# A change to a kernel

A Trainium2 kernel in raw Bass. Each change is traced through the code before it is run; then its result is given, and at the end why.

## The inputs

From the reference program:

~~~python
D_MODEL = 2048
BATCH = 1
SEQ = 256
DEPTH = 1
D_CONV = 512
N_CONV_GROUPS = 4
D_ATT = 1024
N_HEADS = 8
HEAD_DIM = 128
D_CFM = 512
N_CFM_GROUPS = 4
D_MIX = D_CONV + D_ATT + D_CFM
D_IN = 3 * D_CONV + 3 * D_ATT + 2 * D_CFM
SHORT_CONV_W = 3
CFM_CONV_W = 31
MOBA_BLOCK = 256
MOBA_TOPK = 3
Q_CHUNK = 64
N_GROUPS = 4
EXPERTS_PER_GROUP = 8
N_EXPERTS = N_GROUPS * EXPERTS_PER_GROUP
TOPK_IN_GROUP = 2
D_EXPERT = 512
ROW_BLOCK = 128
EPS = 1e-6
NEG = -1e30
kernel_name = 'hymba_parallel_conv_moba_conformer_hmoe'
_drawn_inputs = setup_inputs
def setup_inputs(seed: int = 0) -> dict:
    key = jax.random.key(seed)
    ks = jax.random.split(key, 20)
    L, D = DEPTH, D_MODEL
    def nrm(k, shape, scale):
        return jax.random.normal(k, shape, jnp.float32) * scale
    return {
        'x': nrm(ks[0], (BATCH, SEQ, D), 1.0),
        'norm1_g': 1.0 + nrm(ks[1], (L, D), 0.01),
        'w_in': nrm(ks[2], (L, D, D_IN), D ** -0.5),
        'conv_a_w': nrm(ks[3], (L, SHORT_CONV_W, D_CONV), SHORT_CONV_W ** -0.5),
        'conv_c_w': nrm(ks[4], (L, CFM_CONV_W, D_CFM), CFM_CONV_W ** -0.5),
        'conv_c_b': nrm(ks[5], (L, D_CFM), 0.01),
        'ln_c_g': 1.0 + nrm(ks[6], (L, D_CFM), 0.01),
        'ln_c_b': nrm(ks[7], (L, D_CFM), 0.01),
        'w_out': nrm(ks[8], (L, D_MIX, D), D_MIX ** -0.5),
        'norm2_g': 1.0 + nrm(ks[9], (L, D), 0.01),
        'router_g_w': nrm(ks[10], (L, D, N_GROUPS), D ** -0.5),
        'router_g_b': nrm(ks[11], (L, N_GROUPS), 0.01),
        'router_e_w': nrm(ks[12], (L, D, N_EXPERTS), D ** -0.5),
        'router_e_b': nrm(ks[13], (L, N_EXPERTS), 0.01),
        'w_gate': nrm(ks[14], (L, N_EXPERTS, D, D_EXPERT), D ** -0.5),
        'w_up': nrm(ks[15], (L, N_EXPERTS, D, D_EXPERT), D ** -0.5),
        'w_down': nrm(ks[16], (L, N_EXPERTS, D_EXPERT, D), D_EXPERT ** -0.5),
        'final_g': 1.0 + nrm(ks[17], (D,), 0.01),
    }
def setup_inputs(seed=0):
    import zlib
    import numpy as np
    out = dict(_drawn_inputs(seed))
    spreads = {}
    factors = {'norm1_g': 2.909,
     'conv_c_b': 3.441,
     'ln_c_g': 14.004,
     'ln_c_b': 49.054,
     'norm2_g': 3.218,
     'router_g_b': 8.883,
     'router_e_b': 19.693,
     'final_g': 180.779}
    for name, (base, spread) in spreads.items():
        noise = np.random.default_rng([zlib.crc32(name.encode()), seed]).standard_normal(out[name].shape)
        drawn = base * np.exp(spread * noise) if base else spread * noise
        out[name] = __import__('jax').numpy.asarray(drawn.astype(out[name].dtype))
    for name, factor in factors.items():
        out[name] = (out[name] * factor).astype(out[name].dtype)
    return out
~~~

## The kernel

This version passes the check below. Parts that the changes do not touch are left out, as marked.

~~~python
from contextlib import ExitStack
import concourse.bass as bass
from concourse import mybir
ALU = mybir.AluOpType
ACT = mybir.ActivationFunctionType
AX = mybir.AxisListType
F32 = mybir.dt.float32
F32R = mybir.dt.float32r
I32 = mybir.dt.int32
U32 = mybir.dt.uint32
P = 128
S = 256
T = S // P
D = 2048
C = D // P
NB = 512
J = NB // P
# ... lines 18 to 21 left out
E = GROUPS * PER_GROUP
SLOTS = 2 * S
W_ROWS = 64
OVER = SLOTS // W_ROWS - 1
HD = D // 2
# ... lines 27 to 29 left out
CW = C * NB // STAGES
MASKED = -3.0e33
COL_BG, COL_CG, COL_XV, COL_Q, COL_K, COL_V, COL_A, COL_GATE = 0, 512, 1024, 1536, 2560, 3584, 4608, 5120
FIRST_BLOCKS = [COL_A, COL_GATE, COL_CG, COL_XV, COL_BG]
N_FIRST = len(FIRST_BLOCKS)
# ... lines 35 to 48 stand in the diff
        def sem(name):
            return ctx.enter_context(nc.semaphore(name))
        x_tok = sb("x_tok", [P, T, D])
# ... lines 52 to 56 left out
        pick = sb("pick", [P, T, SLOTS], F32R)
        chosen = sb("chosen", [P, 3, T, E])
        starts = sb("starts", [P, E + OVER + 1])
        counts = sb("counts", [P, E + OVER])
# ... lines 61 to 67 left out
        ring = [sb(f"ring{k}", [P, PIECE]) for k in range(PIECES)]
        spare = sb("spare", [P, 2 * CW])
        ZC = S + TAPS_A - 1
# ... lines 71 to 78 left out
        zone_u = sb("zone_u", [P, max(Z0 + J * ZC, (C + 1) * SLOTS)])
        def u3(at, a_, b_, pat="p (a b) -> p a b"):
# ... lines 81 to 83 left out
        h_tok_c = zone_u[:, 0:T * D].rearrange("p (t k c) -> p t c k", t=T, c=C)
        h2T = u3(T * D, C, S)
        par = zone_u[0:N_PAR, T * D:T * D + NB]
        rg = zone_u[:, T * D + NB:T * D + NB + C * GROUPS]
        re = zone_u[:, T * D + 2 * NB:T * D + 2 * NB + C * E]
        qT, kT = u3(Q0, HALF_HEADS, S), u3(K0, HALF_HEADS, S)
        v_tok = u3(V0, T, NB)
        cvT, tmpT = u3(CV0, J, S), u3(TMP0, J, S)
        sqT = u3(TMP0, J, S)
        hcT, zT = u3(HC0, J, HCW), u3(Z0, J, ZC)
        logits = u3(TMP0, HALF_HEADS, SOFT)
        x_sorted = u3(0, C, SLOTS)
# ... lines 96 to 101 stand in the diff
        before = sb("before", [P, P])
        g1 = sb("g1", [P, C])
        g2 = sb("g2", [P, C])
        rbias = sb("rbias", [GROUPS + E, 1])
        small = sb("small", [P, 72])
        lg = sb("lg", [P, T, GROUPS + E])
        r4 = sb("r4", [P, 4, T, GROUPS])
        r8 = sb("r8", [P, 6, T, PER_GROUP])
        sq_parts = r8[:, 5, :, 0:D // NB]
# ... lines 111 to 127 stand in the diff
        silu_g = sb("silu_g", [P, NB])
        hidden = sb("hidden", [W_ROWS, NB])
        final_w = sb("final_w", [P, D])
# ... lines 131 to 133 left out
        bank = [ctx.enter_context(nc.psum_tensor(f"bank{i}", [P, NB], F32)) for i in range(8)]
# ... lines 135 to 139 left out
        lo_made = sem("lo_made")
        used = sem("used")
        consts = sem("consts")
# ... lines 143 to 175 left out
        y_act = sem("y_act")
# ... lines 177 to 204 left out
        tables_ready = sem("tables_ready")
        piece_loaded = [sem(f"piece_loaded{k}") for k in range(PIECES)]
        in_used = sem("in_used")
        down_used = sem("down_used")
        win_ready = sem("win_ready")
        silu_done = sem("silu_done")
        hidden_ready = sem("hidden_ready")
        turn_started = sem("turn_started")
# ... lines 213 to 227 stand in the diff
        def col(i, n=1):
            return small[:, i:i + n]
        SS, MS, RT_, RSTD = col(0, 2), col(2, 2), col(4, 2), col(6, 2)
        NMAX, ESUM, ERCP, MAX = (small[:, 8 * i:8 * i + 8] for i in range(1, 5))
        GM, GS, GR, PGRP, KM4 = (col(20 + 2 * i, 2) for i in range(5))
        EM, ES, ER, Q1, Q2, KM8 = (col(30 + 2 * i, 2) for i in range(6))
# ... lines 234 to 243 stand in the diff
        def chunk(n):
            return n + 1
        def columns(w, c0):
            return [w[:, m * CM:(m + 1) * CM, bass.ds(c0, NB)] for m in range(STAGES)]
# ... lines 248 to 255 stand in the diff
                    sp.wait_ge(lo_made, chunk(4 * b + (m - 4)))
                dst = stage[m][:, :]
                if len(src.shape) == 3:
                    dst = dst.rearrange("p (c n) -> p c n", c=CM)
                sp.dma_start(dst, src).then_inc(w_loaded[m], 16)
        def split_hi(act, b, br, m):
            act.wait_ge(w_loaded[m], b * 16 + 16)
            if not (isinstance(b, int) and 4 * b + m < PARTS):
                act.wait_ge(used, chunk(4 * b + (m - PARTS)))
            nc.scalar.activation(w_hi[(br + m) % PARTS][:, :], stage[m][:, :], ACT.Copy).then_inc(hi_made, 1)
        def split_lo(dve, b, br, m):
            i = (br + m) % PARTS
            dve.wait_ge(hi_made, chunk(4 * b + m))
            nc.vector.tensor_tensor(w_lo[i][:, :], stage[m][:, :], w_hi[i][:, :].bitcast(F32),
# ... lines 270 to 278 stand in the diff
            for t in range(T):
                sp.dma_start(x_tok[:, t, :], a["x"][0, t * P:(t + 1) * P, :]).then_inc(x_loaded[t], 16)
            for row, src in ((R_WA, a["conv_a_w"][0]), (R_WC, a["conv_c_w"][0]), (R_CB, a["conv_c_b"]),
                             (R_LG, a["ln_c_g"]), (R_LB, a["ln_c_b"])):
                sp.dma_start(par[row:row + src.shape[0], :], src).then_inc(par_loaded, 16)
            sp.dma_start(g1[:, :], a["norm1_g"][0].rearrange("(p c) -> p c", c=C)).then_inc(par_loaded, 16)
            for n, c0 in enumerate(FIRST_BLOCKS):
                load(sp, n, columns(w_in, c0))
                if n == 0:
                    sp.dma_start(g2[:, :], a["norm2_g"][0].rearrange("(p c) -> p c", c=C)).then_inc(router_loaded, 16)
                    sp.dma_start(rg[:, :], a["router_g_w"][0].rearrange("(p c) g -> p (c g)", c=C)).then_inc(router_loaded, 16)
                    sp.dma_start(re[:, :], a["router_e_w"][0].rearrange("(p c) g -> p (c g)", c=C)).then_inc(router_loaded, 16)
                    sp.dma_start(rbias[0:GROUPS, :], a["router_g_b"].rearrange("o g -> g o")).then_inc(router_loaded, 16)
                    sp.dma_start(rbias[GROUPS:, :], a["router_e_b"].rearrange("o g -> g o")).then_inc(router_loaded, 16)
            with sp.Fori(0, N_HALVES) as f:
                for m, c0 in enumerate((COL_Q, COL_K, COL_V)):
# ... lines 295 to 332 stand in the diff
                with sp.Fori(E, E + OVER) as t:
                    e = sp.value_load(over_i[0:1, bass.ds(t - E, 1)], min_val=0, max_val=E - 1)
                    load_expert(t, e)
            for t in range(T):
                for i, half in enumerate(FINAL_HALVES):
                    sp.wait_ge(fin_ready, 2 * t + i + 1)
                    sp.dma_start(out[t * P:(t + 1) * P, half], x_tok[:, t, half]).then_inc(stored, 16)
            sp.wait_ge(stored, 16 * 2 * T)
        @block.gpsimd
        def _(pool):
            step = [0]
            def link(ins):
# ... lines 345 to 351 stand in the diff
            pool.affine_select(out=ident[:, :], in_=ident[:, :], compare_op=ALU.not_equal, fill=1.0,
                               base=0, pattern=[[-1, P]], channel_multiplier=1).then_inc(consts, 1)
            pool.iota(bias_d[:, 0:P], pattern=[[1, P]], base=0, channel_multiplier=-1,
                      allow_small_or_imprecise_dtypes=True)
            link(pool.iota(bias_d[:, P:3 * P], pattern=[[1, 2 * P]], base=-P, channel_multiplier=-1,
                           allow_small_or_imprecise_dtypes=True))
            pool.affine_select(out=bias_d[:, 0:P], in_=bias_d[:, 0:P], compare_op=ALU.is_ge, fill=MASKED,
                               base=0, pattern=[[-1, P]], channel_multiplier=1).then_inc(consts, 1)
            pool.affine_select(out=bias_d[:, P:3 * P], in_=bias_d[:, P:3 * P], compare_op=ALU.is_ge, fill=MASKED,
                               base=P, pattern=[[-1, 2 * P]], channel_multiplier=1).then_inc(consts, 1)
            link(pool.memset(before[:, :], 1.0))
            pool.affine_select(out=before[:, :], in_=before[:, :], compare_op=ALU.is_ge, fill=0.0,
# ... lines 364 to 371 stand in the diff
            pool.tensor_copy(rw[:, :, 0:GROUPS], rg.rearrange("p (c g) -> p c g", c=C)).then_inc(rw_ready, 1)
            pool.tensor_copy(rw[:, :, GROUPS:], re.rearrange("p (c g) -> p c g", c=C)).then_inc(rw_ready, 1)
            pool.wait_ge(rw_ready, 2)
# ... lines 375 to 405 stand in the diff
            def link(ins):
                step[0] += 1
                ins.then_inc(act_step, 1)
                act.wait_ge(act_step, step[0])
# ... lines 410 to 412 left out
            for t in range(T):
                act.wait_ge(x_loaded[t], 16)
                nc.scalar.activation(h_tok[:, t, :], x_tok[:, t, :], ACT.Square, accum_out=SS[:, t:t + 1]).then_inc(sum_sq, 1)
# ... lines 416 to 434 left out
            def a_out():
                act.wait_ge(pads, 2)
                act.wait_ge(used, chunk(3))
                for j in range(J):
                    nc.scalar.activation(hcT[:, j, TAPS_C - 1:HCW], bank[j][:, 0:S], ACT.Copy).then_inc(proj_act, 1)
            def gate_out():
                act.wait_ge(used, chunk(7))
                for j in range(J):
                    nc.scalar.activation(tmpT[:, j, :], bank[4 + j][:, 0:S], ACT.Sigmoid).then_inc(proj_act, 1)
            def cg_out():
                act.wait_ge(used, chunk(11))
                for j in range(J):
                    nc.scalar.activation(zT[:, j, TAPS_A - 1:ZC], bank[j][:, 0:S], ACT.Copy).then_inc(proj_act, 1)
# ... lines 448 to 451 left out
            for j in range(J):
                act.wait_ge(y_f32, j + 1)
                nc.scalar.activation(yT_hi[:, j, :], tmpT[:, j, :], ACT.Copy).then_inc(y_hi_made, 1)
            with act.Fori(0, N_HALVES) as f:
# ... lines 456 to 460 left out
                act.wait_ge(used, chunk(4 * b0 + 3))
                for j in range(J):
                    nc.scalar.activation(qT[:, j, :], bank[4 + j][:, 0:S], ACT.Copy, scale=float(P) ** -0.5).then_inc(proj_act, 1)
# ... lines 464 to 472 left out
                for h in range(HALF_HEADS):
                    act.wait_ge(neg_max, g + (h + 1))
                    for lo, hi, i in ((0, P, 2 * h), (P, 3 * P, 2 * h + 1)):
                        nc.scalar.activation(logits[:, h, lo:hi], logits[:, h, lo:hi], ACT.Exp, bias=NMAX[:, i:i + 1],
                                             accum_out=ESUM[:, i:i + 1]).then_inc(exps, 1)
                split_hi(act, b0 + 3, nb, 0)
                split_hi(act, b0 + 3, nb, 1)
                act.wait_ge(used, chunk(4 * b0 + 11))
                for t in range(T):
                    nc.scalar.activation(v_tok[:, t, :], bank[4 + t][:, :], ACT.Copy).then_inc(proj_act, 1)
                for h in range(HALF_HEADS):
                    act.wait_ge(probs_turned, g + (h + 1))
                    nc.scalar.activation(logits[:, h, :], bank[TURN_BANK[h]][:, 0:SOFT], ACT.Copy).then_inc(probsT_ready, 1)
                for h in range(HALF_HEADS):
                    act.wait_ge(att_out, g + (h + 1))
                    nc.scalar.activation(yT_hi[:, bass.ds(g + (J + h), 1), :].rearrange("p a s -> p (a s)"),
                                         bank[OUT_BANK[h]][:, 0:S], ACT.Copy).then_inc(y_hi_made, 1)
                split_hi(act, b0 + 3, nb, 2)
            for j in range(J):
                act.wait_ge(ln_centred, j + 1)
                nc.scalar.activation(sqT[:, j, :], cvT[:, j, :], ACT.Square).then_inc(ln_square, 1)
# ... lines 494 to 500 left out
            for j in range(J):
                act.wait_ge(ln_out, j + 1)
                nc.scalar.activation(yT_hi[:, 3 * J + j, :], cvT[:, j, :], ACT.Copy).then_inc(y_hi_made, 1)
            nc.scalar.activation(warm[:, :], warm[:, :], ACT.Sqrt)
            def squares(b):
                for t in range(T):
                    act.wait_ge(mixed_added, 2 * b + t + 1)
                    nc.scalar.activation(zone_u[:, (2 * b + t) * NB:(2 * b + t + 1) * NB], x_tok[:, t, b * NB:(b + 1) * NB],
                                         ACT.Square, accum_out=sq_parts[:, t, b:b + 1]).then_inc(sq_made, 1)
# ... lines 510 to 521 left out
            for t in range(T):
                act.wait_ge(h_ready, T + t + 1)
                act.wait_ge(used, chunk(4 * MOE_BLOCK0 - 1))
                nc.scalar.activation(h2_hi[:, t, :], h_tok[:, t, :], ACT.Copy).then_inc(h2_hi_made, 1)
# ... lines 526 to 530 left out
            nc.scalar.activation(cntT, bank[5][0:E, 0:P], ACT.Copy).then_inc(cnt_copied, 1)
            for c in range(1, C, 2):
                act.wait_ge(sorted_done, c + 1)
                nc.scalar.activation(x_sorted[:, c, :], bank[c % 4][:, :], ACT.Copy,
                                     scale=g2[:, c:c + 1]).then_inc(sorted_act, 1)
# ... lines 536 to 579 stand in the diff
            def link(ins):
                step[0] += 1
                ins.then_inc(dve_step, 1)
                dve.wait_ge(dve_step, step[0])
            V = nc.vector
            def rstd_of(n):
                dve.wait_ge(sum_sq, 2 * n)
                V.tensor_scalar(MS, SS, 1.0 / D, EPS, ALU.mult, ALU.add).then_inc(mean_sq, 1)
                dve.wait_ge(root, n)
                link(V.reciprocal(RSTD, RT_))
            dve.sem_inc(att_copied, HALF_HEADS)
            rstd_of(1)
            for t in range(T):
                V.tensor_scalar(h_tok[:, t, :], x_tok[:, t, :], RSTD[:, t:t + 1], None, ALU.mult).then_inc(h_ready, 1)
# ... lines 594 to 609 left out
            def gated(m):
# ... lines 611 to 617 left out
                for j in range(J):
                    V.tensor_scalar(cvT[:, j, :], hcT[:, j, 0:S], parT[:, j, R_WC:R_WC + 1],
                                    parT[:, j, R_CB:R_CB + 1], ALU.mult, ALU.add).then_inc(conv_tap, 1)
            def taps(first, last):
                with dve.Fori(first, last) as i:
                    for j in range(J):
                        dve.wait_ge(conv_tap, i * J + (j + 1 - J))
                        V.scalar_tensor_tensor(cvT[:, j, :], hcT[:, j, bass.ds(i, S)], parT[:, j, bass.ds(i + R_WC, 1)],
                                               cvT[:, j, :], ALU.mult, ALU.add).then_inc(conv_tap, 1)
# ... lines 627 to 631 left out
            def xv_out(m):
                if m == 1:
                    dve.wait_ge(used, chunk(4 * 3 + 3))
# ... lines 635 to 662 left out
            with dve.Fori(0, N_HALVES) as f:
# ... lines 664 to 701 left out
                for h in range(HALF_HEADS):
                    dve.wait_ge(y_hi_made, g + (J + h + 1))
                    at = bass.ds(g + (J + h), 1)
# ... lines 705 to 725 left out
            def add_mixed(b):
                dve.wait_ge(used, chunk(4 * (OUT_BLOCK0 + b) + 3))
                for t in range(T):
                    at = x_tok[:, t, b * NB:(b + 1) * NB]
# ... lines 730 to 745 left out
            V.tensor_scalar(logitsT, bank[5][0:GROUPS + E, 0:S], rbias[:, 0:1], None, ALU.add).then_inc(lt_copied, 1)
# ... lines 747 to 752 left out
            V.tensor_tensor(r4[:, 0], lgrp, spread(GM, GROUPS), ALU.subtract).then_inc(rt_in, 1)
# ... lines 754 to 770 left out
            V.tensor_tensor(r8[:, 0], r8[:, 2], spread(EM, PER_GROUP), ALU.subtract).then_inc(rt_in, 1)
# ... lines 772 to 791 left out
            V.tensor_tensor(chosen[:, 2], chosen[:, 0], chosen[:, 1], ALU.add).then_inc(chosen_ready, 1)
            for t in range(T):
                dve.wait_ge(h2_hi_made, t + 1)
                V.tensor_tensor(h2_lo[:, t, :], h_tok[:, t, :], h2_hi[:, t, :].bitcast(F32),
                                ALU.subtract).then_inc(h2_lo_made, 1)
            dve.wait_ge(pos_done, 1)
            posv = bank[4][:, 128:128 + T * E].rearrange("p (t e) -> p t e", t=T)
            for k in range(2):
                link(V.tensor_tensor(r32[:, k], chosen[:, k], posv, ALU.mult))
                link(V.tensor_reduce(SLOT[:, k * T:(k + 1) * T], r32[:, k], AX.X, ALU.add))
            dve.wait_ge(consts, CONSTS + 1)
            for t in range(T):
# ... lines 804 to 825 stand in the diff
                link(V.tensor_copy(start, starts[:, 0:E]))
                for i in range(OVER):
                    link(V.scalar_tensor_tensor(mask, left, float(W_ROWS), ramp[:, :], ALU.is_gt, ALU.mult))
                    link(V.tensor_reduce(KOV[:, i:i + 1], mask, AX.X, ALU.max))
                    link(V.tensor_scalar(mask, ramp[:, :], KOV[:, i:i + 1], None, ALU.is_equal))
                    V.scalar_tensor_tensor(start, mask, float(W_ROWS), start, ALU.mult, ALU.add)
                    link(V.scalar_tensor_tensor(left, mask, -float(W_ROWS), left, ALU.mult, ALU.add))
                    link(V.tensor_tensor(now, mask, start, ALU.mult))
# ... lines 834 to 876 stand in the diff
                                           ALU.mult, ALU.mult).then_inc(fin_ready, 1)
        @block.tensor
        def _(pe):
            M = nc.tensor
# ... lines 881 to 896 left out
            pe.wait_ge(consts, FIRST_CONSTS)
# ... lines 898 to 903 left out
            def parts(b, br, m):
                pe.wait_ge(lo_made, chunk(4 * b + m))
# ... lines 906 to 911 left out
            def channels(b, br, banks, before_chunk=None):
                for m in range(STAGES):
# ... lines 914 to 916 left out
                    for j in range(J):
                        for i in range(CM):
                            c, at = m * CM + i, slice(i * NB + j * P, i * NB + (j + 1) * P)
# ... lines 920 to 922 left out
            def rows(b, br, banks, left_hi, left_lo, before_chunk=None):
                for m in range(STAGES):
# ... lines 925 to 927 left out
                    for i in range(CM):
                        c, at = m * CM + i, slice(i * NB, (i + 1) * NB)
# ... lines 930 to 941 left out
            with pe.Fori(0, N_HALVES) as f:
# ... lines 943 to 965 left out
                for h in range(HALF_HEADS):
# ... lines 967 to 970 left out
                    M.matmul(dst[:, P:S], v_tok[:, 1, hd], logits[:, h, 2 * P:SOFT], start=False, stop=True).then_inc(att_out, 1)
# ... lines 972 to 990 left out
            pe.wait_ge(mixed_added, 2 * (D // NB))
# ... lines 992 to 1005 left out
            pe.wait_ge(consts, CONSTS)
# ... lines 1007 to 1016 left out
            M.matmul(bank[4][:, 192:192 + E], cntT, before[0:E, 0:E], start=True, stop=True)
            for t in range(T):
                ins = M.matmul(bank[4][:, 224:224 + E], ones[:, :], chosen[:, 2, t, :], start=(t == 0), stop=(t == T - 1))
# ... lines 1020 to 1022 left out
            for c in range(C):
                if c >= 4:
                    pe.wait_ge(sorted_act if c % 2 else sorted_dve, (c - 4) // 2 + 1)
                for t in range(T):
                    M.matmul(bank[c % 4][:, :], h2_hi_c[:, t, c, :], pick[:, t, :], start=(t == 0), stop=False)
                    ins = M.matmul(bank[c % 4][:, :], h2_lo_c[:, t, c, :], pick[:, t, :], start=False, stop=(t == T - 1))
# ... lines 1029 to 1072 stand in the diff
    import numpy as np
    import concourse.bacc as bacc
    from concourse.bass_utils import run_bass_kernel_spmd
    nc = bacc.Bacc("TRN2", target_bir_lowering=False, num_devices=1)
    arrays, aps = {}, {}
    for name in _INS:
        arr = np.ascontiguousarray(inputs[name])
# ... lines 1080 to 1086 stand in the diff
~~~

## The check

Each version is built for the chip and then run in the instruction-level simulator with its race detector on. The run must end, and the outputs must be finite and agree with the reference within bounds. A version can fail by a data race, a semaphore race, a deadlock, NaN or inf, wrong values, a read of memory that it has not written, or a refusal by the build. The simulator fills memory that was never written with NaN and refuses most reads of bytes that still belong to an earlier tile.

## Change 1, to the kernel above

~~~diff
--- before.py
+++ after.py
@@ -35,14 +35,16 @@
 N_HALVES = N_HEADS // HALF_HEADS
 OUT_BLOCK0 = N_FIRST + 3 * N_HALVES
 MOE_BLOCK0 = OUT_BLOCK0 + D // NB
-PIECES = 6
-PIECE = C * NB // 2
+QUARTERS = 4
+PIECES = 2 * QUARTERS + J
+PIECE = C * NB // QUARTERS
+RETURNS = 2 * (D // NB)
 assert MOE_BLOCK0 % 3 == 0 and PARTS == 3 and C % STAGES == 0
 R_WA, R_WC = 0, TAPS_A
 R_CB = R_WC + TAPS_C
 R_LG, R_LB = R_CB + 1, R_CB + 2
 N_PAR = R_LB + 1
-def hybrid_moe_program(nc, a, out, y_sorted):
+def hybrid_moe_program(nc, a, out):
     with ExitStack() as ctx:
         def sb(name, shape, dt=F32):
             return ctx.enter_context(nc.sbuf_tensor(name, shape, dt))
@@ -96,6 +98,9 @@
         x_sorted_pad = zone_u[:, C * SLOTS:C * SLOTS + P]
         win = spare[:, 0:C * W_ROWS].rearrange("p (c n) -> p c n", c=C)
         hiddenT = spare[:, C * W_ROWS:C * W_ROWS + J * W_ROWS]
+        GA0 = C * W_ROWS + J * W_ROWS
+        gates_now = spare[:, GA0:GA0 + T * P].rearrange("p (t r) -> p t r", t=T)
+        gatesT = spare[:, GA0 + T * P:GA0 + 2 * T * P]
         ident = sb("ident", [P, P])
         warm = sb("warm", [1, 1])
         ones = sb("ones", [P, P])
@@ -111,17 +116,15 @@
         r32 = sb("r32", [P, 4, T, E])
         logitsT = zone_u[0:GROUPS + E, C * SLOTS + 2 * P:C * SLOTS + 2 * P + S]
         cntT = zone_u[0:E, C * SLOTS + P:C * SLOTS + 2 * P]
-        row_of = sb("row_of", [P, E + OVER])
+        rank = sb("rank", [P, T, E + OVER])
+        gate_of = sb("gate_of", [P, T, E + OVER])
+        pos = sb("pos", [P, T, E])
+        sq_final = sb("sq_final", [P, T, D // NB])
         ramp = sb("ramp", [P, E])
         iota_row = sb("iota_row", [P, SLOTS])
-        iota_p = sb("iota_p", [P, 1])
+        iota_win = sb("iota_win", [P, 2 * W_ROWS])
         start_i = sb("start_i", [1, E + OVER + 1], I32)
-        count_i = sb("count_i", [1, E + OVER], I32)
         over_i = sb("over_i", [1, 2 * OVER], I32)
-        row_i = sb("row_i", [P, E + OVER], I32)
-        row_now = sb("row_now", [P, 1], I32)
-        row_p = sb("row_p", [P, 3])
-        slot_i = sb("slot_i", [P, 2 * T], I32)
         with ExitStack() as mixers:
             y_hi, y_lo = (mixers.enter_context(nc.sbuf_tensor(n, [P, C * S], F32R)) for n in ("y_hi", "y_lo"))
         y_rows = sb("y_rows", [P, HD])
@@ -213,15 +216,14 @@
         hidden_turned = sem("hidden_turned")
         hiddenT_ready = sem("hiddenT_ready")
         y_dve = sem("y_dve")
-        row_ready = sem("row_ready")
-        y_stored = sem("y_stored")
-        store_started = sem("store_started")
-        rows_free = sem("rows_free")
         fg_loaded = sem("fg_loaded")
-        slot_ready = sem("slot_ready")
-        gathered = [[sem(f"gathered{k}_{t}") for t in range(T)] for k in range(2)]
+        gates_made = sem("gates_made")
+        gates_turned = sem("gates_turned")
+        gatesT_ready = sem("gatesT_ready")
+        scattered = sem("scattered")
+        returned = sem("returned")
+        fin_squared = sem("fin_squared")
         fin_ms = sem("fin_ms")
-        fin_added = sem("fin_added")
         fin_root = sem("fin_root")
         fin_ready = sem("fin_ready")
         stored = sem("stored")
@@ -234,10 +236,9 @@
         GATE1, GATE2, TOP = col(42, 2), col(44, 2), col(46, 2)
         SLOT = small[:, 48:52]
         KOV, NONE = small[:, 52:52 + OVER], small[:, 52 + OVER:52 + 2 * OVER]
-        ROW_Q, ROW_H, ROW_2 = (row_p[:, i:i + 1] for i in range(3))
         UPPER = slice(W_ROWS, 2 * W_ROWS)
         FINAL_HALVES = (slice(0, D // 2), slice(D // 2, D))
-        FIRST_CONSTS, CONSTS = 2, 7
+        FIRST_CONSTS, CONSTS = 2, 6
         w_in = a["w_in"][0].rearrange("(p c) n -> p c n", c=C)
         w_out = a["w_out"][0].rearrange("(c p) n -> p c n", p=P)
         CM = C // STAGES
@@ -248,8 +249,8 @@
         def expert_pieces(e):
             gate, up, down = (a[n][0][bass.ds(e, 1)].rearrange("e (p x) n -> p (e x n)", p=P)
                               for n in ("w_gate", "w_up", "w_down"))
-            first, second = slice(0, PIECE), slice(PIECE, 2 * PIECE)
-            return [gate[:, first], up[:, first], gate[:, second], up[:, second], down[:, first], down[:, second]]
+            quarter = [slice(q * PIECE, (q + 1) * PIECE) for q in range(QUARTERS)]
+            return [w[:, at] for at in quarter for w in (gate, up)] + [down[:, at] for at in quarter]
         def load(sp, b, chunks):
             for m, src in enumerate(chunks):
                 if not (isinstance(b, int) and b == 0):
@@ -270,9 +271,8 @@
                                     ALU.subtract).then_inc(lo_made, 1)
         def x_sorted_from(first):
             return zone_u[:, bass.ds(first, C * SLOTS)].rearrange("p (c n) -> p c n", c=C)[:, :, 0:W_ROWS]
-        def gathered_rows(k, t):
-            return ring[k][:, t * D:(t + 1) * D]
         SCORE_BANK, TURN_BANK, OUT_BANK = (6, 7, 0, 1), (2, 3, 6, 7), (4, 5, 0, 1)
+        BACK_BANK, LAST_BANK, BACK_ORDER = (1, 3, 6, 7), (0, 2, 4, 5), (0, 2, 1, 3)
         block = ctx.enter_context(nc.Block())
         @block.sync
         def _(sp):
@@ -295,38 +295,31 @@
                     load(sp, f * 3 + (N_FIRST + m), columns(w_in, f * NB + c0))
             def load_piece(k, src):
                 sp.dma_start(ring[k][:, :], src).then_inc(piece_loaded[k], 16)
-            def load_even_pieces(t, e):
-                pieces = expert_pieces(e)
-                sp.wait_ge(in_used, 2 * t - 1)
-                load_piece(0, pieces[0])
-                sp.wait_ge(in_used, 2 * t)
-                load_piece(2, pieces[2])
-                sp.wait_ge(down_used, 2 * t - 1)
-                load_piece(4, pieces[4])
             first_pieces = expert_pieces(0)
             for b in range(D // NB):
                 load(sp, OUT_BLOCK0 + b, columns(w_out, b * NB))
                 if b == 1:
                     sp.wait_ge(used, chunk(4 * OUT_BLOCK0 - 1))
-                    load_piece(0, first_pieces[0])
-                    load_piece(1, first_pieces[1])
-            sp.wait_ge(lo_made, chunk(4 * MOE_BLOCK0 - 1))
-            load_piece(2, first_pieces[2])
-            load_piece(3, first_pieces[3])
+                    for k in range(4):
+                        load_piece(k, first_pieces[k])
+            for k in range(4, 8):
+                sp.wait_ge(lo_made, chunk(4 * (MOE_BLOCK0 - 1) + k - 4))
+                load_piece(k, first_pieces[k])
             sp.wait_ge(used, chunk(4 * MOE_BLOCK0 - 1))
-            load_piece(4, first_pieces[4])
-            load_piece(5, first_pieces[5])
+            for k in range(8, PIECES):
+                load_piece(k, first_pieces[k])
             sp.wait_ge(sorted_done, C)
             sp.dma_start(final_w[:, :], a["final_g"].rearrange("(o d) -> o d", o=1).broadcast_to([P, D])).then_inc(fg_loaded, 16)
             def load_expert(t, e):
                 for k, src in enumerate(expert_pieces(e)):
-                    if k in (0, 2):
-                        sp.wait_ge(in_used, 2 * t + (k // 2 - 1))
-                    if k >= 4:
-                        sp.wait_ge(down_used, 2 * t + (k - 5))
+                    if k < 2 * QUARTERS:
+                        if k % 2 == 0:
+                            sp.wait_ge(in_used, QUARTERS * t + (k // 2 + 1 - QUARTERS))
+                    else:
+                        sp.wait_ge(down_used, J * t + (k - 2 * QUARTERS + 1 - J))
                     load_piece(k, src)
             with sp.Fori(1, E) as e:
-                load_even_pieces(e, e)
+                load_expert(e, e)
             sp.wait_ge(tables_ready, 1)
             flag = sp.value_load(over_i[0:1, OVER:OVER + 1], min_val=0, max_val=E)
             with sp.If(flag > 0):
@@ -345,7 +338,6 @@
                 step[0] += 1
                 ins.then_inc(pool_step, 1)
                 pool.wait_ge(pool_step, step[0])
-            pool.sem_inc(rows_free, 1)
             pool.memset(warm[:, :], 1.0).then_inc(warm_set, 1)
             pool.memset(ones[:, :], 1.0).then_inc(consts, 1)
             link(pool.memset(ident[:, :], 0.0))
@@ -364,8 +356,8 @@
                                base=-1, pattern=[[1, P]], channel_multiplier=-1).then_inc(consts, 1)
             pool.iota(ramp[:, :], pattern=[[-1, E]], base=E, channel_multiplier=0,
                       allow_small_or_imprecise_dtypes=True).then_inc(consts, 1)
-            pool.iota(iota_p[:, :], pattern=[[1, 1]], base=0, channel_multiplier=1,
-                      allow_small_or_imprecise_dtypes=True).then_inc(consts, 1)
+            pool.iota(iota_win[:, :], pattern=[[0, 2], [1, W_ROWS]], base=0, channel_multiplier=0,
+                      allow_small_or_imprecise_dtypes=True)
             pool.iota(iota_row[:, :], pattern=[[1, SLOTS]], base=0, channel_multiplier=0,
                       allow_small_or_imprecise_dtypes=True).then_inc(consts, 1)
             pool.wait_ge(router_loaded, 16 * 5)
@@ -375,31 +367,6 @@
             pool.wait_ge(turned, C // 2)
             pool.memset(zT[:, :, 0:TAPS_A - 1], 0.0).then_inc(pads, 1)
             pool.memset(hcT[:, :, 0:TAPS_C - 1], 0.0).then_inc(pads, 1)
-            halves = y_sorted.rearrange("s (h d) -> (s h) d", h=2)
-            def store_rows(t):
-                pool.wait_ge(y_act, t + 2)
-                pool.wait_ge(y_dve, t + 2)
-                pool.wait_ge(row_ready, t + 1)
-                pool.sem_inc(store_started, 1)
-                pool.indirect_dma_start(
-                    out=halves, out_offset=bass.IndirectOffsetOnAxis(ap=row_now[:, 0:1], axis=0),
-                    in_=y_rows[:, :], in_offset=None, bounds_check=2 * SLOTS - 1,
-                    oob_is_err=False).then_inc(y_stored, 16)
-                pool.wait_ge(y_stored, 16 * t + 16)
-                pool.sem_inc(rows_free, 1)
-            with pool.Fori(0, E) as e:
-                store_rows(e)
-            pool.wait_ge(tables_ready, 1)
-            flag = pool.value_load(over_i[0:1, OVER:OVER + 1], min_val=0, max_val=E)
-            with pool.If(flag > 0):
-                with pool.Fori(E, E + OVER) as t:
-                    store_rows(t)
-            for t in range(T):
-                for k in range(2):
-                    pool.indirect_dma_start(
-                        out=gathered_rows(k, t), out_offset=None, in_=y_sorted,
-                        in_offset=bass.IndirectOffsetOnAxis(ap=slot_i[:, k * T + t:k * T + t + 1], axis=0),
-                        bounds_check=SLOTS - 1, oob_is_err=True).then_inc(gathered[k][t], 16)
         @block.scalar
         def _(act):
             step = [0]
@@ -536,44 +503,47 @@
             def window(t):
                 first = act.value_load(start_i[0:1, bass.ds(t, 1)], min_val=0, max_val=SLOTS)
                 nc.scalar.activation(win, x_sorted_from(first), ACT.Copy).then_inc(win_ready, 1)
-            def load_odd(k, t):
-                act.dma_start(ring[k][:, :], expert_pieces(t)[k]).then_inc(piece_loaded[k], 16)
-            def expert_act(t, loads_next):
-                if loads_next:
-                    act.wait_ge(in_used, 2 * t + 1)
-                    load_odd(1, t + 1)
-                act.wait_ge(in_used, 2 * t + 2)
-                if loads_next:
-                    load_odd(3, t + 1)
+            def expert_act(t):
+                act.wait_ge(in_used, QUARTERS * t + QUARTERS)
                 nc.scalar.activation(silu_g[UPPER, :], bank[0][0:W_ROWS, :], ACT.Silu).then_inc(silu_done, 1)
                 window(t + 1)
-                act.wait_ge(down_used, 2 * t + 2)
-                if loads_next:
-                    load_odd(5, t + 1)
-                act.wait_ge(rows_free, t + 1)
+                act.wait_ge(gates_turned, t + 1)
+                nc.scalar.activation(gatesT, bank[2][:, J * W_ROWS:J * W_ROWS + T * P], ACT.Copy).then_inc(gatesT_ready, 1)
+                act.wait_ge(down_used, J * t + J)
+                if not (isinstance(t, int) and t == 0):
+                    act.wait_ge(scattered, RETURNS * t)
                 nc.scalar.activation(y_rows[:, 0:NB], bank[4][:, :], ACT.Copy).then_inc(y_act, 1)
-            act.sem_inc(y_act, 1)
             act.wait_ge(starts_ready, 1)
             act.wait_ge(sorted_act, C // 2)
             act.wait_ge(sorted_dve, C // 2)
             window(0)
-            expert_act(0, True)
+            expert_act(0)
             act.wait_ge(tables_ready, 1)
-            with act.Fori(1, E - 1) as e:
-                expert_act(e, True)
-            expert_act(E - 1, False)
+            flag = act.value_load(over_i[0:1, OVER:OVER + 1], min_val=0, max_val=E)
+            with act.Fori(1, E) as e:
+                expert_act(e)
             nc.scalar.activation(warm[:, :], warm[:, :], ACT.Sqrt)
-            flag = act.value_load(over_i[0:1, OVER:OVER + 1], min_val=0, max_val=E)
             with act.If(flag > 0):
                 with act.Fori(E, E + OVER) as t:
-                    expert_act(t, False)
+                    expert_act(t)
                 nc.scalar.activation(warm[:, :], warm[:, :], ACT.Sqrt)
-            for t in range(T):
-                act.wait_ge(fin_added, t + 1)
-                nc.scalar.activation(zone_u[:, t * D:(t + 1) * D], x_tok[:, t, :], ACT.Square,
-                                     accum_out=SS[:, t:t + 1]).then_inc(fin_root, 1)
+                act.wait_ge(returned, RETURNS * (E + OVER) + RETURNS // 2)
+            def final_squares(t, i):
+                n = BACK_ORDER[i]
+                act.wait_ge(returned, RETURNS * (E - 1) + RETURNS // 2 + t * (D // NB) + i + 1)
+                nc.scalar.activation(zone_u[:, (4 * t + n) * NB:(4 * t + n + 1) * NB], x_tok[:, t, n * NB:(n + 1) * NB],
+                                     ACT.Square, accum_out=sq_final[:, t, n:n + 1]).then_inc(fin_squared, 1)
+            def final_root(t):
                 act.wait_ge(fin_ms, t + 1)
                 nc.scalar.activation(RT_[:, t:t + 1], MS[:, t:t + 1], ACT.Sqrt).then_inc(fin_root, 1)
+            for n in range(D // NB):
+                final_squares(0, n)
+            final_squares(1, 0)
+            final_squares(1, 1)
+            final_root(0)
+            final_squares(1, 2)
+            final_squares(1, 3)
+            final_root(1)
         @block.vector
         def _(dve):
             step = [0]
@@ -804,22 +774,21 @@
                 link(V.tensor_scalar(pick[:, t, :], iota_row[:, :], SLOT[:, t:t + 1], None, ALU.is_equal))
                 V.scalar_tensor_tensor(pick[:, t, :], iota_row[:, :], SLOT[:, T + t:T + t + 1], pick[:, t, :].bitcast(F32), ALU.is_equal,
                                        ALU.add).then_inc(pick_ready, 1)
-            link(V.tensor_copy(slot_i[:, :], SLOT))
             link(V.memset(starts[:, E + OVER:], 0.0))
             link(V.tensor_copy(starts[:, 0:E], bank[4][:, 192:192 + E]))
             link(V.tensor_copy(counts[:, 0:E], bank[4][:, 224:224 + E]))
             V.memset(x_sorted_pad, 0.0)
             V.tensor_copy(start_i[:, 0:E], starts[0:1, 0:E]).then_inc(starts_ready, 1)
-            link(V.tensor_scalar(ROW_H, iota_p[:, 0:1], float(W_ROWS), None, ALU.is_ge))
-            link(V.scalar_tensor_tensor(ROW_Q, ROW_H, -float(W_ROWS), iota_p[:, 0:1], ALU.mult, ALU.add))
-            link(V.scalar_tensor_tensor(ROW_2, ROW_Q, 2.0, ROW_H, ALU.mult, ALU.add))
+            V.tensor_copy(pos[:, :, :], posv)
+            for t in range(T):
+                V.tensor_tensor(rank[:, t, 0:E], posv[:, t, :], starts[:, 0:E], ALU.subtract)
+                link(V.tensor_scalar(gate_of[:, t, 0:E], chosen[:, 0, t, :], GATE1[:, t:t + 1], None, ALU.mult))
+            for t in range(T):
+                V.scalar_tensor_tensor(gate_of[:, t, 0:E], chosen[:, 1, t, :], GATE2[:, t:t + 1], gate_of[:, t, 0:E],
+                                       ALU.mult, ALU.add)
             for c in range(0, C, 2):
                 dve.wait_ge(sorted_done, c + 1)
                 V.tensor_scalar(x_sorted[:, c, :], bank[c % 4][:, :], g2[:, c:c + 1], None, ALU.mult).then_inc(sorted_dve, 1)
-            def row_table(at):
-                link(V.tensor_scalar(row_of[:, at], counts[:, at], ROW_Q, float(8 * SLOTS), ALU.is_le, ALU.mult))
-                link(V.scalar_tensor_tensor(row_of[:, at], starts[:, at], 2.0, row_of[:, at], ALU.mult, ALU.add))
-                link(V.tensor_scalar(row_i[:, at], row_of[:, at], ROW_2, None, ALU.add))
             def crowded_tables():
                 left, start, mask, now = (over[:, i, :] for i in range(4))
                 V.tensor_copy(left, counts[:, 0:E])
@@ -834,43 +803,71 @@
                     link(V.tensor_reduce(starts[:, E + i:E + i + 1], now, AX.X, ALU.add))
                     link(V.tensor_tensor(now, mask, left, ALU.mult))
                     link(V.tensor_reduce(counts[:, E + i:E + i + 1], now, AX.X, ALU.add))
-                row_table(slice(E, E + OVER))
                 V.tensor_copy(start_i[:, E:], starts[0:1, E:])
                 link(V.tensor_scalar(NONE, KOV, -1.0, float(E), ALU.mult, ALU.add))
                 link(V.tensor_scalar(NONE, NONE, float(E - 1), None, ALU.min))
                 link(V.tensor_copy(over_i[:, 0:OVER], NONE[0:1, :]))
                 link(V.tensor_copy(over_i[:, OVER:2 * OVER], KOV[0:1, :]))
                 V.engine_nop().then_inc(tables_ready, 1)
-            def expert_dve(t):
+            def made_gates(t):
+                if not (isinstance(t, int) and t == 0):
+                    dve.wait_ge(gates_turned, t)
+                for h in range(T):
+                    V.tensor_scalar(gates_now[:, h, :], iota_win[:, :], rank[:, h, bass.ds(t, 1)], gate_of[:, h, bass.ds(t, 1)],
+                                    ALU.is_equal, ALU.mult).then_inc(gates_made, 1)
+            def return_rows(t, h, banks):
+                for i, n in enumerate(BACK_ORDER):
+                    dve.wait_ge(scattered, RETURNS * t + (4 * h + i + 1))
+                    at = x_tok[:, h, n * NB:(n + 1) * NB]
+                    V.tensor_tensor(at, at, bank[banks[n]][:, :], ALU.add).then_inc(returned, 1)
+            def hidden_rows(t):
                 dve.wait_ge(silu_done, t + 1)
                 V.tensor_tensor(hidden[:, :], silu_g[UPPER, :], bank[0][UPPER, :], ALU.mult).then_inc(hidden_ready, 1)
                 dve.wait_ge(hidden_turned, t + 1)
                 V.tensor_copy(hiddenT, bank[2][:, 0:J * W_ROWS]).then_inc(hiddenT_ready, 1)
-                dve.wait_ge(rows_free, t + 1)
-                V.tensor_copy(row_now[:, :], row_i[:, bass.ds(t, 1)]).then_inc(row_ready, 1)
-                dve.wait_ge(down_used, 2 * t + 2)
+            def upper_rows(t):
+                dve.wait_ge(down_used, J * t + J)
+                if not (isinstance(t, int) and t == 0):
+                    dve.wait_ge(scattered, RETURNS * t)
                 V.tensor_copy(y_rows[:, NB:HD], bank[5][:, :]).then_inc(y_dve, 1)
-            dve.sem_inc(y_dve, 1)
-            row_table(slice(0, E))
+            dve.sem_inc(returned, RETURNS // 2)
+            made_gates(0)
             crowded_tables()
-            with dve.Fori(0, E) as e:
-                expert_dve(e)
+            hidden_rows(0)
+            upper_rows(0)
             flag = dve.value_load(over_i[0:1, OVER:OVER + 1], min_val=0, max_val=E)
+            with dve.Fori(1, E) as e:
+                made_gates(e)
+                return_rows(e - 1, 0, BACK_BANK)
+                hidden_rows(e)
+                return_rows(e - 1, 1, BACK_BANK)
+                upper_rows(e)
+            return_rows(E - 1, 0, BACK_BANK)
+            return_rows(E - 1, 1, LAST_BANK)
             with dve.If(flag > 0):
+                mask, now, kept = r32[:, 0, 0, :], r32[:, 1, :, :], r32[:, 2, 0, 0:2 * T]
+                for i in range(OVER):
+                    link(V.tensor_scalar(mask, ramp[:, :], KOV[:, i:i + 1], None, ALU.is_equal))
+                    every = mask.unsqueeze(1).broadcast_to([P, T, E])
+                    link(V.tensor_tensor(now, pos[:, :, :], every, ALU.mult))
+                    link(V.tensor_reduce(kept[:, 0:T], now, AX.X, ALU.add))
+                    V.tensor_scalar(rank[:, :, E + i], kept[:, 0:T], starts[:, E + i:E + i + 1], None, ALU.subtract)
+                    link(V.tensor_tensor(now, gate_of[:, :, 0:E], every, ALU.mult))
+                    link(V.tensor_reduce(gate_of[:, :, E + i], now, AX.X, ALU.add))
                 with dve.Fori(E, E + OVER) as t:
-                    expert_dve(t)
-            for t in range(T):
-                dve.wait_ge(gathered[0][t], 16)
-                link(V.scalar_tensor_tensor(x_tok[:, t, :], gathered_rows(0, t), GATE1[:, t:t + 1],
-                                            x_tok[:, t, :], ALU.mult, ALU.add))
-                dve.wait_ge(gathered[1][t], 16)
-                V.scalar_tensor_tensor(x_tok[:, t, :], gathered_rows(1, t), GATE2[:, t:t + 1],
-                                       x_tok[:, t, :], ALU.mult, ALU.add).then_inc(fin_added, 1)
+                    made_gates(t)
+                    hidden_rows(t)
+                    upper_rows(t)
+                    return_rows(t, 0, BACK_BANK)
+                    return_rows(t, 1, BACK_BANK)
             dve.wait_ge(fg_loaded, 16)
-            for t in range(T):
-                dve.wait_ge(fin_root, 2 * t + 1)
+            def final_mean(t):
+                dve.wait_ge(fin_squared, (D // NB) * (t + 1))
+                link(V.tensor_reduce(SS[:, t:t + 1], sq_final[:, t, :], AX.X, ALU.add))
                 V.tensor_scalar(MS[:, t:t + 1], SS[:, t:t + 1], 1.0 / D, EPS, ALU.mult, ALU.add).then_inc(fin_ms, 1)
-                dve.wait_ge(fin_root, 2 * t + 2)
+            for t in range(T):
+                final_mean(t)
+                dve.wait_ge(fin_root, t + 1)
                 link(V.reciprocal(RSTD[:, t:t + 1], RT_[:, t:t + 1]))
                 for half in FINAL_HALVES:
                     V.scalar_tensor_tensor(x_tok[:, t, half], x_tok[:, t, half], RSTD[:, t:t + 1], final_w[:, half],
@@ -1029,44 +1026,88 @@
                 ins.then_inc(sorted_done, 1)
             pe.wait_ge(sorted_act, C // 2)
             pe.wait_ge(sorted_dve, C // 2)
-            def expert_pe(t):
-                pe.wait_ge(win_ready, t + 1)
-                for half in range(2):
-                    pe.wait_ge(piece_loaded[2 * half], 16 * t + 16)
-                    pe.wait_ge(piece_loaded[2 * half + 1], 16 * t + 16)
-                    for i in range(C // 2):
-                        c, at = half * (C // 2) + i, slice(i * NB, (i + 1) * NB)
-                        M.matmul(bank[0][0:W_ROWS, :], win[:, c, :], ring[2 * half][:, at], start=(c == 0), stop=(c == C - 1))
-                        ins = M.matmul(bank[0][UPPER, :], win[:, c, :], ring[2 * half + 1][:, at],
-                                       start=(c == 0), stop=(c == C - 1))
-                    ins.then_inc(in_used, 1)
+            def gate_up(t, q):
+                for k in (2 * q, 2 * q + 1):
+                    pe.wait_ge(piece_loaded[k], 16 * t + 16)
+                for i in range(C // QUARTERS):
+                    c, at = q * (C // QUARTERS) + i, slice(i * NB, (i + 1) * NB)
+                    M.matmul(bank[0][0:W_ROWS, :], win[:, c, :], ring[2 * q][:, at], start=(c == 0), stop=(c == C - 1))
+                    ins = M.matmul(bank[0][UPPER, :], win[:, c, :], ring[2 * q + 1][:, at], start=(c == 0), stop=(c == C - 1))
+                ins.then_inc(in_used, 1)
+            def turn_gates(t):
+                pe.wait_ge(gates_made, T * t + T)
+                for h in range(T):
+                    at = J * W_ROWS + h * P
+                    ins = M.transpose(bank[2][:, at:at + P], gates_now[:, h, :], ident[:, :])
+                ins.then_inc(gates_turned, 1)
+            def turn_hidden(t):
                 pe.wait_ge(hidden_ready, t + 1)
                 pe.sem_inc(turn_started, 1)
                 for j in range(J):
                     ins = M.transpose(bank[2][:, j * W_ROWS:(j + 1) * W_ROWS],
                                       hidden[:, :].rearrange("p (k j) -> p j k", j=J)[:, j, :], ident[0:W_ROWS, 0:W_ROWS])
                 ins.then_inc(hidden_turned, 1)
+            def down(t):
                 pe.wait_ge(hiddenT_ready, t + 1)
+                if not (isinstance(t, int) and t == 0):
+                    pe.wait_ge(y_act, t)
+                    pe.wait_ge(y_dve, t)
+                for j in range(J):
+                    pe.wait_ge(piece_loaded[2 * QUARTERS + j], 16 * t + 16)
+                    for n in range(2):
+                        for upper in range(2):
+                            at = (2 * upper + n) * NB
+                            ins = M.matmul(bank[4 + n][upper * W_ROWS:(upper + 1) * W_ROWS, :],
+                                           hiddenT[:, j * W_ROWS:(j + 1) * W_ROWS], ring[2 * QUARTERS + j][:, at:at + NB],
+                                           start=(j == 0), stop=(j == J - 1))
+                    ins.then_inc(down_used, 1)
+            def scatter(t, h, banks):
+                pe.wait_ge(gatesT_ready, t + 1)
                 pe.wait_ge(y_act, t + 1)
                 pe.wait_ge(y_dve, t + 1)
-                for half in range(2):
-                    pe.wait_ge(piece_loaded[4 + half], 16 * t + 16)
-                    for i in range(J // 2):
-                        j = half * (J // 2) + i
-                        for n in range(2):
-                            for upper in range(2):
-                                at = i * D + (2 * upper + n) * NB
-                                ins = M.matmul(bank[4 + n][upper * W_ROWS:(upper + 1) * W_ROWS, :],
-                                               hiddenT[:, j * W_ROWS:(j + 1) * W_ROWS], ring[4 + half][:, at:at + NB],
-                                               start=(j == 0), stop=(j == J - 1))
-                    ins.then_inc(down_used, 1)
-            with pe.Fori(0, E) as e:
-                expert_pe(e)
+                for n in BACK_ORDER:
+                    rows_at = UPPER if n >= 2 else slice(0, W_ROWS)
+                    at = (n % 2) * NB
+                    M.matmul(bank[banks[n]][:, :], gatesT[rows_at, h * P:(h + 1) * P], y_rows[rows_at, at:at + NB],
+                             start=True, stop=True).then_inc(scattered, 1)
+            def banks_free(t, h):
+                pe.wait_ge(returned, RETURNS * t + (4 * h + RETURNS // 2))
+            pe.wait_ge(win_ready, 1)
+            for q in range(QUARTERS):
+                gate_up(0, q)
+            turn_gates(0)
+            turn_hidden(0)
+            down(0)
             pe.wait_ge(tables_ready, 1)
             flag = pe.value_load(over_i[0:1, OVER:OVER + 1], min_val=0, max_val=E)
+            with pe.Fori(1, E) as e:
+                pe.wait_ge(win_ready, e + 1)
+                gate_up(e, 0)
+                gate_up(e, 1)
+                banks_free(e - 1, 0)
+                scatter(e - 1, 0, BACK_BANK)
+                gate_up(e, 2)
+                gate_up(e, 3)
+                banks_free(e - 1, 1)
+                scatter(e - 1, 1, BACK_BANK)
+                turn_gates(e)
+                turn_hidden(e)
+                down(e)
+            banks_free(E - 1, 0)
+            scatter(E - 1, 0, BACK_BANK)
+            scatter(E - 1, 1, LAST_BANK)
             with pe.If(flag > 0):
                 with pe.Fori(E, E + OVER) as t:
-                    expert_pe(t)
+                    pe.wait_ge(win_ready, t + 1)
+                    banks_free(t, 0)
+                    for q in range(QUARTERS):
+                        gate_up(t, q)
+                    turn_gates(t)
+                    turn_hidden(t)
+                    down(t)
+                    for h in range(T):
+                        banks_free(t, h)
+                        scatter(t, h, BACK_BANK)
 _INS = ["x", "norm1_g", "w_in", "conv_a_w", "conv_c_w", "conv_c_b", "ln_c_g", "ln_c_b", "w_out", "norm2_g",
         "router_g_w", "router_g_b", "router_e_w", "router_e_b", "w_gate", "w_up", "w_down", "final_g"]
 def kernel(**inputs):
@@ -1080,7 +1121,6 @@
         arrays[f"in_{name}"] = arr
         aps[name] = nc.dram_tensor(f"in_{name}", arr.shape, mybir.dt.from_np(arr.dtype), kind="ExternalInput").ap()
     out = nc.dram_tensor("out", (1, S, D), F32, kind="ExternalOutput").ap()
-    y_sorted = nc.dram_tensor("y_sorted", (SLOTS, D), F32, kind="Internal").ap()
-    hybrid_moe_program(nc, aps, out[0], y_sorted)
+    hybrid_moe_program(nc, aps, out[0])
     result = run_bass_kernel_spmd(nc, [arrays], core_ids=[0])
     return result.results[0]["out"]
~~~

### Trace

1. Hunks in order.
 - Constants: QUARTERS=4, PIECES=12, PIECE=2048, RETURNS=8. `y_sorted` is gone.
 - `spare`: GA0=1280, `gates_now` 1280:1536, `gatesT` 1536:1792.
 - Tables: `rank`, `gate_of`, `pos`, `sq_final`, `iota_win` in; row tables and `slot_i` out.
 - Semaphores: `gates_made`, `gates_turned`, `gatesT_ready`, `scattered`, `returned`, `fin_squared` in. CONSTS 7→6.
 - SP: twelve pieces, all loaded by SP.
 - GpSimd: `iota_win` in, the indirect stores and gathers out.
 - ACT: copies `gatesT` from bank 2; final squares per block.
 - DVE: builds gates, adds banks into `x_tok`; overflow tables.
 - PE: `turn_gates` (bank 2), `scatter` (banks 1,3,6,7, then 0,2,4,5), `banks_free`.

2. Space. The ring was 6*4096 floats and is 12*2048, both 24576. New tables are 78+78+64+8+128=356 floats, removed ones 126, so growth is about 920 bytes. The full total cannot be formed, since allocations are left out. `spare` holds 2*CW=4096 floats with STAGES=4, and 1792 fits.

3. Ring aliasing. Do the new pieces overwrite staging too early? Old pieces 0,1 (four CW chunks) waited for `used` at OUT_BLOCK0, pieces 2,3 for the last `lo_made`, and 4,5 for the last `used`. The new groups 0–3, 4–7, 8–11 keep those boundaries. Pieces 4–7 wait `lo_made >= 4*(MOE_BLOCK0-1)+(k-4)+1`, one stage each. This fits stage[m] lying in ring[4+m]; the definitions are left out.

4. Loads in the loop. t=1,k=0 waits in_used 1; k=6 waits 4; k=8 waits down_used 1; k=11 waits 4. At t=31, k=0 waits 121, which is gate_up(30,0). PE waits 16t+16 on a per-piece semaphore with one load in flight. Each closes on the line `in_used, QUARTERS * t + (k // 2 + 1 - QUARTERS)` or its `down_used` twin.

5. Constants. Increments are ones, ident, bias twice, before, ramp (6), iota_row (7). DVE waits CONSTS+1=7 and PE waits 6, which covers `before` at 5. `iota_win` has no increment of its own but precedes `iota_row` on the same queue. GpSimd cores run their shares independently, yet `iota_row` completes only when each core has done its share, and each core did its `iota_win` share first. Its pattern has 2*64=128 elements for a 128-wide output.

6. Gate tables on DVE. `starts` is linked before `rank` reads it, and each first `gate_of` write is linked. Is the second `gate_of` write, without link, complete before `made_gates(0)` takes it as a scalar? DVE waits sorted_done 15; PE for c=14 waited sorted_dve 6, from the c=10 instruction, later than the gate writes. That chain orders it.

7. Values. `gates_now[token,h,r]` equals gate where r%64 == pos-start, duplicated for both row halves. Its transpose has slot rows and token columns. `y_rows` rows 0–63 hold output blocks 0,1 and rows 64–127 blocks 2,3; scatter takes UPPER for n>=2 and column (n%2)*NB. The products agree. An unchosen token has gate 0, and surplus window rows are finite. For overflow, the masked pos minus starts[E+i] gives the rank; an absent expert gives gate 0. The down piece j is row 4p+j, matching the "(k j)" view.

8. Return counts. `returned` starts at 4. banks_free(0,0) needs 4; banks_free(0,1) needs 8, after return_rows(0,0); banks_free(1,0) needs 12. At t=31, banks_free(31,0) needs 252=4+31*8. Final squares wait 252+1 up to 260, the exact totals. The overflow total is 4+39*8=316, as ACT waits. `scattered` waits 8t before `y_rows` is rewritten.

9. Deadlock question in trip e. DVE: made_gates(e), return(e-1,0), hidden(e), return(e-1,1), upper(e). PE: gate_up 0,1, scatter(e-1,0), gate_up 2,3, scatter(e-1,1), turns, down. hidden(e) needs scatter(e-1,1) issued, which needs only return(e-1,0). ACT's gates copy needs turn_gates(e), before turn_hidden. No cycle appears.

10. Banks 0,4,5 and the last banks. gate_up(e,0) follows down(e-1), which waited hiddenT_ready. LAST_BANK is written after gatesT_ready, y_act and y_dve of E-1. Lower and upper row tiles in scatter go to different banks. Overflow starts at returned 260.

11. Bank 2. `turn_gates` writes columns 256:512, `turn_hidden` columns 0:256. ACT runs `activation(gatesT, bank[2][:, J * W_ROWS:...])` after gates_turned t+1. PE's next work is `pe.wait_ge(hidden_ready, t + 1)`, then transposes into bank 2. Does anything order ACT's read before those writes? hidden_ready comes from DVE after silu_done, and ACT's silu precedes its gates copy, with `window(t+1)` between them. PE waits gatesT_ready only in `scatter`, after the turn and down. So ACT's read and PE's write are unordered in one bank.

12. The overlap by hand. After silu, ACT copies 1024 window elements, near 1 µs, then reads bank 2. DVE multiplies 512 elements in about 0.7 µs, PE then turns four blocks, and DVE reads bank 2 for `hiddenT`. These fall near the same moment. The DVE read is likewise unordered with ACT's read. The Trainium skill's PSUM page says that two engines on one bank and quadrant collide even at disjoint columns, reads against reads included, and that semaphores must guard by bank. The columns are disjoint, so a byte-range detector alone would not object.

13. Other reuse. `gatesT` is rewritten only after gates_turned, and turn_gates(t) follows scatter(t-1) in PE order. `gates_now` waits gates_turned t. Final squares write `zone_u` after y_act of E-1, hence after the expert loop's last window read.

14. Weighing. Counts, values, aliasing and progress close. The one open fault is bank 2: ACT's gates copy against PE's hidden transposes and DVE's `hiddenT` copy, from expert 0 on. It breaks the bank rule on almost any timing; the doubt is whether the check looks by bank or by byte. The forecast is a PSUM bank conflict, with a pass nearly as likely.

Verdict before the run: it fails with a data race (chance of passing: 49 in 100).

### Result

The version failed with a data race.

~~~text
PsumBankConflict: PSUM bank conflict (core 0): PE WRITE(bank2) and the earlier Activation READ(bank2) both use PSUM bank 2, partitions 0-31, and nothing orders them: the earlier instruction is Activation instruction #196 and engine PE is only synchronized with Activation instructions through #194.
Prior Instruction I-904 : ACT Activation wait:S[gates_turned]>=1 out=[dt.float32@spare_set+1536:[[4096, 128], [1, 256]]] in=[dt.float32@bank2_set+256:[[512, 128], [1, 256]], 0, 1, 0] func=ActivationFunctionType.Copy  update:S[gatesT_ready]++1
Current Instruction I-4913 :  PE Matmult out=[dt.float32@bank2_set:[[512, 128], [1, 64]]] in=[dt.float32@ident_set:[[128, 64], [1, 64]], dt.float32@hidden_set:[[512, 64], [4, 128]]] start_tensor_calc=True stop_tensor_calc=True is_transpose=True tile_size=(64, 128) tile_position=(0, 0) 
~~~

## Trying a fix

Step 11 found this. The earlier party is ACT's `gatesT` copy, I-904, reading bank 2 from column 256; the later is I-4913, the first 64-column transpose of `turn_hidden`. PE is synchronized with ACT only through #194, not #196. PE must wait for `gatesT_ready` before that write.

~~~diff
--- before.py
+++ after.py
@@ -1042,4 +1042,5 @@
                 ins.then_inc(gates_turned, 1)
             def turn_hidden(t):
+                pe.wait_ge(gatesT_ready, t + 1)
                 pe.wait_ge(hidden_ready, t + 1)
                 pe.sem_inc(turn_started, 1)
~~~

The wait puts ACT's bank 2 read before the hidden transposes, and through `hidden_turned` before DVE's `hiddenT` read, in every expert and the overflow loop. ACT reaches its copy after `silu_done`, `window(t + 1)` and `gates_turned`, none of which needs the hidden turn, so no cycle arises. Counts and space stay unchanged. The remaining risk is a later fault the first one hid, in the return path, the final squares or left-out lines; a pass is likely. Chance of passing: 84 in 100.

The patched version deadlocked.

~~~text
DeadlockException: Deadlock detected!
simulate(): machine quiescent with 20 timeline(s) still parked — deadlock:
  core 0 I-1017: parked on SemWait { wait: SyncWait { sync_type: semaphore, id: 203, ant_name: Some("fin_ms"), wait_mode: sem_ge_imm, wait_value: Some(1), wait_reg: None }, receive_overhead_ns: 8 }
  core 0 I-1019: parked on DeviceAcquire { device: Engine { engine: Activation, component: WAIT_STAGE }, role: OTHER, parts: DeviceParts { mask: 65535, mode: 0 } }
  core 0 I-1021: parked on DeviceAcquire { device: Engine { engine: Activation, component: WAIT_STAGE }, role: OTHER, parts: DeviceParts { mask: 65535, mode: 0 } }
  core 0 I-1023: parked on DeviceAcquire { device: Engine { engine: Activation, component: WAIT_STAGE }, role: OTHER, parts: DeviceParts { mask: 65535, mode: 0 } }
[cut]
~~~

### A second try, on top of the first

The bank conflict is gone, and a second fault that it hid now shows. The message parks I-1017 on `fin_ms` at 1; later ACT instructions queue behind it, and the rest is cut. Only DVE's `final_mean` raises `fin_ms`, just after a `link`. `link` counts at build time in `step[0]`, while `dve_step` rises only for executed instructions. The change put five links times OVER=7, that is 35, under `dve.If(flag > 0)`. With the branch skipped, which the hang makes likely, the next link waits for a count 35 too high. The repair must keep both counts equal on both paths. Hoisting the table loop before the `If` does so: an absent expert has KOV 0, `ramp` holds 32 to 1, so its mask and gates are zero.

~~~diff
--- before.py
+++ after.py
@@ -845,14 +845,14 @@
             return_rows(E - 1, 0, BACK_BANK)
             return_rows(E - 1, 1, LAST_BANK)
+            mask, now, kept = r32[:, 0, 0, :], r32[:, 1, :, :], r32[:, 2, 0, 0:2 * T]
+            for i in range(OVER):
+                link(V.tensor_scalar(mask, ramp[:, :], KOV[:, i:i + 1], None, ALU.is_equal))
+                every = mask.unsqueeze(1).broadcast_to([P, T, E])
+                link(V.tensor_tensor(now, pos[:, :, :], every, ALU.mult))
+                link(V.tensor_reduce(kept[:, 0:T], now, AX.X, ALU.add))
+                V.tensor_scalar(rank[:, :, E + i], kept[:, 0:T], starts[:, E + i:E + i + 1], None, ALU.subtract)
+                link(V.tensor_tensor(now, gate_of[:, :, 0:E], every, ALU.mult))
+                link(V.tensor_reduce(gate_of[:, :, E + i], now, AX.X, ALU.add))
             with dve.If(flag > 0):
-                mask, now, kept = r32[:, 0, 0, :], r32[:, 1, :, :], r32[:, 2, 0, 0:2 * T]
-                for i in range(OVER):
-                    link(V.tensor_scalar(mask, ramp[:, :], KOV[:, i:i + 1], None, ALU.is_equal))
-                    every = mask.unsqueeze(1).broadcast_to([P, T, E])
-                    link(V.tensor_tensor(now, pos[:, :, :], every, ALU.mult))
-                    link(V.tensor_reduce(kept[:, 0:T], now, AX.X, ALU.add))
-                    V.tensor_scalar(rank[:, :, E + i], kept[:, 0:T], starts[:, E + i:E + i + 1], None, ALU.subtract)
-                    link(V.tensor_tensor(now, gate_of[:, :, 0:E], every, ALU.mult))
-                    link(V.tensor_reduce(gate_of[:, :, E + i], now, AX.X, ALU.add))
                 with dve.Fori(E, E + OVER) as t:
                     made_gates(t)
~~~

Every DVE link now runs whether or not the overflow branch is taken, so `dve_step` matches `step[0]` at `final_mean` and `fin_ms` rises. The hoisted lines read `pos`, `KOV`, `starts` and `gate_of`, all written earlier, and write overflow columns that only DVE reads. Space is unchanged. ACT and PE have no links in their branches. What remains is a wrong value or an ordering fault in the final stage, which the deadlock may have hidden; a pass is likely. Chance of passing: 88 in 100.

The patched version passed the check.

The run confirms both repairs together under this check's inputs: no bank conflict and no deadlock; the patched version was not run on a chip. The `gatesT_ready` wait and the hoisted tables cure the two faults. They give up the overlap of ACT's `gatesT` copy with PE's hidden transposes, and the skipping of the overflow tables when no expert is crowded. The passing run says little of the crowded path, since that branch was skipped: on a taken branch the hoist changes no `link` count, so it could not have ended the hang.

## Why change 1 failed

The first rule is in the message and on the Trainium skill's PSUM page: two engines must be ordered by bank and 32-partition quadrant, so disjoint columns do not help. Before the change, bank 2 held only the hidden transposes in the expert loop. Its one reader there was DVE, and PE waited for `hiddenT_ready` before going on to `down`.

The second rule is that a count kept in Python and a semaphore raised on the chip must agree on every path that reaches a wait for that count. `link` adds to `step[0]` once per call while the program is built, but `dve_step` rises only when the instruction runs. Before the change no DVE `link` stood under `dve.If(flag > 0)`: `expert_dve` has none, and `row_table` for the overflow rows was called from `crowded_tables`, outside the branch.

A chip could be harmed by the first fault: by the same page, a TensorE write against a ScalarE read there raises `PSUM_COLLISION` and spoils the read, if the accesses overlap. That overlap was not run.

The trace in hindsight. Step 11 decided the first failure, with the exact pair, and step 12 brought the bank rule. The message settles step 14's doubt about "whether the check looks by bank or by byte": the check goes by bank.

Step 14 is false in "Counts, values, aliasing and progress close" and "The one open fault is bank 2". The second run deadlocked on a `link` count that no step looked at, and the patched version passed once those links stood outside the branch. Step 9's "No cycle appears" holds for the expert loop but covers only that loop; the hang came after it, in the final stage.

Step 3 leaned on left-out staging definitions.

To carry over. When a change puts a new PSUM result in a bank that already has users on another engine, check that any two accesses by different engines to one bank and 32-partition quadrant are ordered, reads against reads included, even at disjoint columns. When it puts a build-time-counted wait inside a branch, check the count after the branch is skipped.
